# Two-layer encoder with differential attention, spatial gating and convolutional feed-forward

A Trainium2 kernel in raw Bass, and a series of changes to it. Each change is traced through the code, then its result is given.

The kernel runs two layers over two requests of 256 tokens, with one instruction stream per engine and hand-written semaphores between the streams. Weights arrive in 256-column slots that are split into a high and a low part, and the tensor engine adds three products per contraction step into banks 0 to 3. Attention is cut into 32 units per layer, one for each head, request and query tile. `logits` writes both maps of a unit into `map_banks` (PSUM banks 4 and 5) and posts `qk_done`; `softmax_in` on the vector engine reads them, adds the relative bias and posts `biased`. The exponentials, normalization, transpose and value product follow through further semaphores, interleaved with the projection matmuls of later slots.

## The inputs

The reference program's inputs, by name, type and shape:

~~~text
x_prompt: float32 [1, 256, 1024]
x_sample: float32 [1, 256, 1024]
rel_bias: float32 [32, 8]
g_mix: float32 [2, 1024]
w_in: float32 [2, 1024, 7168]
sgu_g: float32 [2, 1024]
sgu_w: float32 [2, 8, 128, 128]
sgu_b: float32 [2, 8, 128]
lam_qk: float32 [2, 4, 64]
sub_g: float32 [2, 128]
w_br: float32 [2, 2, 1024, 1024]
w_out: float32 [2, 1024, 1024]
g_ffn: float32 [2, 1024]
w_up: float32 [2, 1024, 5632]
conv_w: float32 [2, 3, 5632]
conv_b: float32 [2, 5632]
w_down: float32 [2, 2816, 1024]
g_final: float32 [1024]
~~~

## The kernel

This version passes the check below. Parts that the changes do not touch are left out, as marked.

~~~python
import math
import numpy as np
import concourse.bass as bass
from concourse import mybir
F32 = mybir.dt.float32
F32R = mybir.dt.float32r
ALU = mybir.AluOpType
ACT = mybir.ActivationFunctionType
AX = mybir.AxisListType
P = 128
D_MODEL = 1024
KT = D_MODEL // P
SEQ = 256
REQS = 2
N = REQS * SEQ
TOK = N // P
DEPTH = 2
HEADS = 8
GROUPS = 8
D_FF = 2816
FT = D_FF // P
CONV_W = 3
EPS = 1e-6
N_BUCKETS = 32
MAX_DIST = 128
ATTN_SCALE = 64 ** -0.5
CW = 256
PAIRS = D_MODEL // CW
FSLOT = D_FF // CW
DCH = [(0, 8), (8, 7), (15, 7)]
COL_U, COL_VA, COL_Q, COL_K, COL_VB, COL_GA, COL_GB = (D_MODEL * i for i in range(7))
S_R = 0
S_U = S_R + 4 * PAIRS
S_M1 = S_U + PAIRS
S_M2 = S_M1 + 2 * PAIRS
S_O = S_M2 + 2 * PAIRS
S_F = S_O + PAIRS
S_D = S_F + 2 * FSLOT
SLOTS = S_D + 3 * PAIRS
HALVES = 2 * SLOTS
EVACS = 2 * S_D + 2 * PAIRS
UNITS = 4 * HEADS
assert SLOTS % 2 == 0
def kd(s):
    s %= SLOTS
    return KD_BESIDE if 4 <= s < S_M1 else KD_FIRST if s < 4 else KD_REST
KD_FIRST, KD_BESIDE, KD_REST = 4, 1, 3
C_CONV = 0
C_NEXT = 4 * 2 * FT
C_FFN = C_NEXT + KT
C_FIRST = C_FFN + KT
C_SUB = C_FIRST + KT
C_ONE = C_SUB + 1
C_LAM = C_ONE + 1
C_SUBS = C_LAM + 1
NPAR = C_SUBS + 1
ROWS2 = C_ONE - P
def lam_init(layer):
    return 0.8 - 0.6 * math.exp(-0.3 * layer)
def bucket_onehot():
    f = np.float32
    half = N_BUCKETS // 2
    exact = half // 2
    rel = np.arange(-(SEQ - 1), SEQ)
    dist = np.abs(rel)
    big = exact + (np.log(np.maximum(dist, 1).astype(f) / f(exact)) / f(math.log(MAX_DIST / exact))
                   * f(half - exact)).astype(np.int32)
    bucket = np.where(rel > 0, half, 0) + np.where(dist < exact, dist, np.minimum(big, half - 1))
    return (bucket[None, :] == np.arange(N_BUCKETS)[:, None]).astype(f)
def encoder_kernel(nc, x_prompt, x_sample, rel_bias, g_mix, w_in, sgu_g, sgu_w, sgu_b, lam_qk, sub_g,
                   w_br, w_out, g_ffn, w_up, conv_w, conv_b, w_down, g_final, y_prompt, y_sample):
    onehot = nc.inline_tensor(bucket_onehot(), "bucket_onehot")
    x_spill = nc.dram_tensor("x_spill", [P, KT, N], F32, kind="Internal")
    bias_rows = nc.dram_tensor("bias_rows", [HEADS, P, 2 * SEQ], F32, kind="Internal")
    KB = 1024
    first_byte = -(-nc.sbuf_base // 64) * 64
    def sb(name, at_kb, shape, dt=F32):
        return nc.alloc_sbuf_tensor_at(name, shape, dt, offset=first_byte + int(at_kb * KB))
# ... lines 79 to 85 left out
    def small(name, shape):
        t = nc.alloc_sbuf_tensor_at(name, shape, F32, offset=first_byte + small_at[0])
        small_at[0] += -(-4 * math.prod(shape[1:]) // 32) * 32
        assert small_at[0] <= 87 * KB
        return t
# ... lines 91 to 119 left out
    bias_t = sb("bias_t", 167, [P, HEADS, 3 * P])
    logit = [sb(f"logit{i}", 179 + 2 * i, [P, 2, SEQ]) for i in range(2)]
    attn = [sb(f"attn{i}", 183 + i, [P, SEQ]) for i in range(2)]
    attn_t = [sb(f"attn_t{i}", 185 + 2 * i, [P, 2, SEQ]) for i in range(2)]
    head_o = sb("head_o", 189, [P, N])
    head_sq = sb("head_sq", 191, [P, N])
# ... lines 126 to 140 left out
    g_lo = sb("g_lo", 151, [P, FT, N], F32R)
    up = [sb(f"up{i}", 131 + 2 * i, [P, REQS, SEQ]) for i in range(2)]
    conv = [sb(f"conv{i}", 195 + 2 * i, [P, REQS, SEQ]) for i in range(2)]
    act = [sb(f"act{i}", 199 + 2 * i, [P, REQS, SEQ]) for i in range(2)]
    gated = [sb(f"gated{i}", 203 + 2 * i, [P, N]) for i in range(2)]
    x_tok = sb("x_tok", 103, [P, TOK, D_MODEL])
    par_rows = sb("par_rows", 151, [P, DEPTH, 2, P])
    lam_in = sb("lam_in", 153, [P, DEPTH, 4, 64])
    lam_pr = sb("lam_pr", 155, [P, DEPTH, 2, 64])
    buckets = sb("buckets", 157, [N_BUCKETS, 2 * SEQ - 1])
    table = sb("table", 159, [N_BUCKETS, HEADS])
    bias_v = sb("bias_v", 187, [HEADS, 2 * SEQ])
    gain_fin = sb("gain_fin", 199, [P, D_MODEL])
    y_tok = sb("y_tok", 151, [P, TOK, D_MODEL])
    bank = [nc.alloc_psum_tensor(f"bank{i}", [P, 512], F32) for i in range(4)]
    map_banks = nc.alloc_psum_tensor("map_banks", [P, 2, 512], F32)
    bank += [map_banks[:, m, :] for m in range(2)]
    bank += [nc.alloc_psum_tensor(f"bank{i}", [P, 512], F32) for i in (6, 7)]
    PAR_BANK = 4
    LOGIT, TRANS, HEAD = 4, 6, 7
    def f32(ap):
        return ap.bitcast(F32)
# ... lines 163 to 182 left out
    sguw_t, sguw_ok = sem("sguw_t"), sem("sguw_ok")
    qk_done, biased, max_ok, exp_ok = sem("qk_done"), sem("biased"), sem("max_ok"), sem("exp_ok")
    recip_ok, wt_ok, map1_ok, attn_ok = sem("recip_ok"), sem("wt_ok"), sem("map1_ok"), sem("attn_ok")
    trans_done, attn_t_ok, pv_done = sem("trans_done"), sem("attn_t_ok"), sem("pv_done")
# ... lines 187 to 201 left out
    Y_ORDER = range(TOK)
    Y_BANKS = (4, 5, 6, 0, 1)
    PAR_LOADS = 7
    SETUP_EVACS = KT
    def evac_n(l, e):
        return l * EVACS + (SETUP_EVACS + e + 1)
    def slot_evac(s, half):
        return 2 * s + half
    def down_evac(pair, half):
        return 2 * S_D + 2 * pair + half
    def proj_n(l, s, half, off=0):
        return l * HALVES + off + (2 * s + half + 1)
    def units(i):
        return i // 4, (i // 2) % 2, i % 2
# ... lines 216 to 218 left out
    def _(sp):
# ... lines 220 to 222 left out
        with sp.Fori(0, DEPTH) as l:
            def load(s, src, off=0, n=8):
                sp.wait_ge(lo_vector, l * SLOTS + off + (s + 1))
                sp.wait_ge(lo_pool, l * SLOTS + off + (s + 1))
                sp.dma_start(raw[s % 2][:, 0:n, :], src).then_inc(raw_in[s % 2], 16)
            def block_of(w, col, kt=(0, 8)):
                v = w[bass.ds(l, 1)].rearrange("a (t p) c -> p (a t) c", p=P)
                return v[:, kt[0]:kt[0] + kt[1], bass.ds(col, CW)]
            br = w_br.rearrange("l b k c -> l (b k) c")
            mixing_w = sgu_w[bass.ds(l, 1)].rearrange("a g t s -> t (a g) s")
            for p in range(PAIRS):
                for n, col in enumerate((COL_Q, COL_K, COL_VB, COL_VA)):
# ... lines 235 to 239 left out
                    if (p, n) == (1, 0):
                        sp.wait_ge(sguw_t, l * 2 + 2)
                        sp.wait_ge(bias_out, 16)
                        toeplitz = bass.AP(bias_rows, P - 1, [[2 * SEQ - 1, P], [2 * SEQ * P, HEADS], [1, 3 * P]])
                        sp.dma_start(bias_t[:, :, :], toeplitz).then_inc(bias_in, 16)
            with sp.Fori(0, PAIRS // 2) as j:
# ... lines 246 to 250 left out
            sbias_row = sgu_b[bass.ds(l, 1)].rearrange("a g t -> (a g t)").partition_broadcast(P)
            sp.wait_ge(qk_done, l * UNITS + UNITS)
            sp.dma_start(gain_b[:, :], gain_row)\
              .then_inc(sgu_in, 16)
# ... lines 255 to 308 left out
            def split(s, off=0, n=8):
                p_ = s % 2
                pool.wait_ge(hi_split, 2 * (l * SLOTS + off) + 2 * (s + 1))
                nc.gpsimd.tensor_tensor(w_lo[p_][:, kd(s):n, :], raw[p_][:, kd(s):n, :], f32(w_hi[p_][:, kd(s):n, :]),
                                        ALU.subtract).then_inc(lo_pool, 1)
# ... lines 314 to 343 left out
    def _(sc):
        def norm_operands(norm, m, ready, scale, first=False):
            sc.wait_ge(evacuated, ready)
            nc.scalar.activation(xg_hi[:, m, :], x_res[:, m, :], ACT.Identity, scale=scale).then_inc(xg_hi_ok, 1)
            if m >= 2:
                sc.wait_ge(sum_ok, norm * (KT - 1) + max(1, m - 2))
            elif not first:
                sc.wait_ge(sum_ok, norm * (KT - 1))
            nc.scalar.activation(sq[m % 2][:, :], x_res[:, m, :], ACT.Square).then_inc(sq_ok, 1)
        def split_slot(l, s, off=0, n=8, free=True):
            sc.wait_ge(raw_in[s % 2], (l * SLOTS + off) * 8 + 16 * (s // 2 + 1))
            if free:
                sc.wait_ge(proj_done, proj_n(l, s - 2, 1, 2 * off))
            nc.scalar.activation(w_hi[s % 2][:, 0:kd(s), :], raw[s % 2][:, 0:kd(s), :], ACT.Copy).then_inc(hi_split, 1)
            nc.scalar.activation(w_hi[s % 2][:, kd(s):n, :], raw[s % 2][:, kd(s):n, :], ACT.Copy).then_inc(hi_split, 1)
        def norm_rms(norm):
            sc.wait_ge(ss_done, norm + 1)
            nc.scalar.activation(ln_buf[:, :], bank[HEAD][:, :], ACT.Ln, scale=1.0 / D_MODEL, bias=eps[:, :])\
              .then_inc(log_ok, 1)
            sc.wait_ge(log_ok, norm + 1)
            nc.scalar.activation(rms[:, :], ln_buf[:, :], ACT.Exp, scale=-0.5).then_inc(rms_ok, 1)
# ... lines 365 to 391 left out
        sc.wait_ge(setup_c, 2 * DEPTH + 1)
        nc.scalar.dma_start(bias_rows.ap()[:, :, 0:2 * SEQ - 1],
                            bias_v[:, 0:2 * SEQ - 1].unsqueeze(1).to_broadcast([HEADS, P, 2 * SEQ - 1]))\
          .then_inc(bias_out, 16)
        with sc.Fori(0, DEPTH) as l:
            def split(s, off=0, n=8, free=True):
                split_slot(l, s, off, n, free)
            def qk_hi(p, o):
                h, t = 2 * p + o % 2, qk_f32[o % 2]
                sc.wait_ge(evacuated, evac_n(l, slot_evac(S_R + 4 * p + o // 2, o % 2)))
                if h >= 3:
                    sc.wait_ge(qk_done, l * UNITS + 4 * (h - 2))
                if (p, o) == (0, 3):
                    sc.wait_ge(spilled, l * 16 + 16)
                dst = (q_hi if o < 2 else k_hi)[h % 3]
                nc.scalar.activation(dst[:, :], t[:, :], ACT.Copy).then_inc(qk_hi_ok, 1)
            def exps(r, i):
                a = 8 * r + i
                sc.wait_ge(max_ok, l * UNITS + a + 1)
                for m in range(2):
                    nc.scalar.activation(logit[i % 2][:, m, :], logit[i % 2][:, m, :], ACT.Exp,
                                         bias=neg_max[i % 2][:, m:m + 1],
                                         accum_out=exp_sum[i % 2][:, m:m + 1]).then_inc(exp_ok, 1)
            def turned(r, i):
                a, j, (_h, _r, qt) = 8 * r + i, i // 2, units(i)
                sc.wait_ge(trans_done, l * UNITS + a + 1)
                if 4 * r + j >= 2 and qt == 0:
                    sc.wait_ge(pv_done, l * 16 + 4 * r + j - 1)
                nc.scalar.activation(attn_t[j % 2][:, :, qt * P:(qt + 1) * P],
                                     bank[TRANS][:, 0:2 * P].rearrange("p (k q) -> p k q", k=2), ACT.Copy)\
                  .then_inc(attn_t_ok, 1)
            def head_out(h):
                if h:
                    sc.wait_ge(yb_lo_ok, l * HEADS + h)
                sc.wait_ge(pv_done, l * 16 + 2 * h + 2)
                nc.scalar.activation(head_o[:, :], bank[HEAD][:, :], ACT.Copy).then_inc(head_o_ok, 1)
                sc.wait_ge(head_o_ok, l * HEADS + h + 1)
                nc.scalar.activation(head_sq[:, :], head_o[:, :], ACT.Square).then_inc(head_sq_ok, 1)
            def head_norm(h):
                sc.wait_ge(head_ss, l * HEADS + h + 1)
                nc.scalar.activation(head_rms[:, :], bank[HEAD][:, :], ACT.Ln, scale=1.0 / P, bias=eps[:, :])\
                  .then_inc(head_ln_ok, 1)
                sc.wait_ge(head_ln_ok, l * HEADS + h + 1)
                nc.scalar.activation(head_rms[:, :], head_rms[:, :], ACT.Exp, scale=-0.5).then_inc(head_rms_ok, 1)
            def head_hi(h):
                sc.wait_ge(head_y_ok, l * HEADS + h + 1)
                nc.scalar.activation(yb_hi[:, h, :], head_o[:, :], ACT.Copy).then_inc(yb_hi_ok, 1)
            def va_squares(p, half):
                sc.wait_ge(evacuated, evac_n(l, slot_evac(S_R + 4 * p + 3, half)))
                for t in (2 * half, 2 * half + 1):
                    n = 4 * p + t
                    if n:
                        sc.wait_ge(va_sq_ok, l * 16 + n)
                    nc.scalar.activation(junk[:, :], va[:, p, t, :], ACT.Square,
                                         accum_out=va_sq[:, t, p:p + 1]).then_inc(va_sq_ok, 1)
# ... lines 447 to 501 left out
            def sigmoid(s, off, half):
                sc.wait_ge(evacuated, evac_n(l, slot_evac(s, half)) + 2 * off)
                nc.scalar.activation(gate[half][:, :], gate[half][:, :], ACT.Sigmoid).then_inc(gate_ok, 1)
            def gating_hi(j, half):
                sc.wait_ge(mix_y_ok, l * 8 + j * 2 + (half + 1))
                nc.scalar.activation(ya_hi[:, bass.ds(2 * j + half, 1), :].rearrange("p a n -> p (a n)"),
                                     mix[half][:, :], ACT.Copy).then_inc(ya_hi_ok, 1)
# ... lines 509 to 541 left out
            def conv_centre(ab, i, half):
                sc.wait_ge(evacuated, evac_n(l, slot_evac(S_F + ab, half)) + 4 * i)
                if (ab, half) == (0, 0):
                    sc.wait_ge(conv_par_ok, l * FSLOT + i + 1)
                nc.scalar.activation(conv[half][:, :, :], up[half][:, :, :], ACT.Identity,
                                     bias=conv_par[:, 3, ab, half:half + 1],
                                     scale=conv_par[:, 1, ab, half:half + 1]).then_inc(conv1_ok, 1)
# ... lines 549 to 564 left out
            def gated_hi(i, half):
                sc.wait_ge(gated_ok, (l * FSLOT + i) * 2 + (half + 1))
                nc.scalar.activation(g_hi[:, bass.ds(2 * i + half, 1), :].rearrange("p a n -> p (a n)")
                                     if not isinstance(i, int) else g_hi[:, 2 * i + half, :],
                                     gated[half][:, :], ACT.Copy).then_inc(g_hi_ok, 1)
# ... lines 570 to 590 left out
    def _(ve):
# ... lines 592 to 594 left out
        def take_parameters(l):
            for b in range(2):
                ve.wait_ge(par_t, 2 * l + b + 1)
                n = P if b == 0 else ROWS2
                nc.vector.tensor_copy(par_all[:, l, b * P:b * P + n], bank[PAR_BANK + 2 * (l % 2) + b][:, 0:n])\
                  .then_inc(setup_c, 1)
        take_parameters(0)
        def split_x(norm, m, ready, gain):
            ve.wait_ge(evacuated, ready)
            ve.wait_ge(xg_hi_ok, norm * KT + (m + 1))
            nc.vector.scalar_tensor_tensor(xg_lo[:, m, :], x_res[:, m, :], gain, f32(xg_hi[:, m, :]),
                                           ALU.mult, ALU.subtract).then_inc(xg_lo_ok, 1)
        def copy_x(m):
            ve.wait_ge(setup_t, m + 1)
            nc.vector.tensor_copy(x_res[:, m, :], bank[m % 4][:, :]).then_inc(evacuated, 1)
# ... lines 610 to 624 left out
        for l in range(DEPTH):
            nc.vector.tensor_tensor(lam_pr[:, l], pairs[:, l, :, 0, :], pairs[:, l, :, 1, :], ALU.mult)\
              .then_inc(lam_pr_ok, 1)
        ve.wait_ge(lam_pr_ok, DEPTH)
        nc.vector.tensor_reduce(lam_s[:, :, :], lam_pr[:, :, :, :], AX.X, ALU.add).then_inc(lam_s_ok, 1)
        ve.wait_ge(lam_e_ok, 1)
        for l in range(DEPTH):
            nc.vector.tensor_tensor(lam_s[:, l, 0:1], lam_e[:, l, 1:2], lam_e[:, l, 0:1], ALU.subtract)\
              .then_inc(lam_ok, 1)
        ve.wait_ge(lam_ok, DEPTH)
        for l in range(DEPTH):
            nc.vector.tensor_scalar(par_all[:, l, C_LAM:C_LAM + 1], lam_s[:, l, 0:1], -lam_init(l), None, ALU.add)\
              .then_inc(lam_ok, 1)
        ve.wait_ge(setup_c, 2 * DEPTH)
        for l in range(DEPTH):
            nc.vector.tensor_scalar(par_all[:, l, C_SUBS:C_SUBS + 1], par_all[:, l, C_SUB:C_SUB + 1],
                                    1.0 - lam_init(l), None, ALU.mult).then_inc(lam_ok, 1)
        ve.wait_ge(setup_t, KT + 1)
        nc.vector.tensor_copy(bias_v[:, 0:2 * SEQ - 1], bank[4][0:HEADS, 0:2 * SEQ - 1]).then_inc(setup_c, 1)
        ve.wait_ge(lam_ok, 3 * DEPTH)
        with ve.Fori(0, DEPTH) as l:
            par_of_l = par_all[:, bass.ds(l, 1), :].rearrange("p a c -> p (a c)")
            ve.wait_ge(xg_lo_ok, l * 16 + 8)
            nc.vector.tensor_copy(par[:, :], par_of_l)\
              .then_inc(par_ok, 1)
            def split(s, off=0):
                p_ = s % 2
                ve.wait_ge(hi_split, 2 * (l * SLOTS + off) + (2 * s + 1))
                nc.vector.tensor_tensor(w_lo[p_][:, 0:kd(s), :], raw[p_][:, 0:kd(s), :], f32(w_hi[p_][:, 0:kd(s), :]),
                                        ALU.subtract).then_inc(lo_vector, 1)
            def qk_lo(p, o):
                h, t = 2 * p + o % 2, qk_f32[o % 2]
                hi, lo = ((q_hi, q_lo) if o < 2 else (k_hi, k_lo))
                ve.wait_ge(qk_hi_ok, l * 16 + 4 * p + (o + 1))
                nc.vector.tensor_tensor(lo[h % 3][:, :], t[:, :], f32(hi[h % 3][:, :]), ALU.subtract)\
                  .then_inc(qk_lo_vector, 1)
            def per_token(ap, t, n):
                return rms_col[:, t:t + 2].unsqueeze(2).to_broadcast([P, 2, n])
            def evac_round(p, n, half):
                s = S_R + 4 * p + n
                b = bank[2 * (s % 2) + half]
                ve.wait_ge(proj_done, proj_n(l, s, half))
                if n < 2:
                    if n == 0 and p == 0 and half == 0:
                        ve.wait_ge(rms_ok, 2 * l + 1)
                    if n or p:
                        ve.wait_ge(qk_lo_vector, l * 16 + 4 * p + (2 * n + half - 1))
                    nc.vector.tensor_tensor(qk_f32[half][:, :], b[:, :], rms[:, :], ALU.mult).then_inc(evacuated, 1)
                else:
                    t = 2 * half
                    if n == 2 and p == 0 and half == 0:
                        ve.wait_ge(rms_col_ok, l + 1)
                        ve.wait_ge(spilled, l * 16 + 16)
                    if n == 2 and p >= 2 and half == 0:
                        ve.wait_ge(pv_done, l * 16 + 4 * (p - 1))
                    dst = v_tok[p % 2][:, t:t + 2, :] if n == 2 else va[:, p, t:t + 2, :]
                    nc.vector.tensor_tensor(dst, b[:, :].rearrange("p (t c) -> p t c", t=2),
                                            per_token(rms_col, t, CW), ALU.mult).then_inc(evacuated, 1)
            def softmax_in(r, i):
                a, (hh, _r, qt) = 8 * r + i, units(i)
                if a == 0:
                    ve.wait_ge(bias_in, l * 16 + 16)
                ve.wait_ge(qk_done, l * UNITS + a + 1)
                head = 2 * r + hh
                rel = bias_t[:, head:head + 1, P - qt * P:P - qt * P + SEQ].to_broadcast([P, 2, SEQ])
                nc.vector.scalar_tensor_tensor(
                    logit[i % 2][:, :, :], map_banks[:, :, 0:SEQ],
                    ATTN_SCALE, rel, ALU.mult, ALU.add).then_inc(biased, 1)
                ve.wait_ge(biased, l * UNITS + a + 1)
                nc.vector.tensor_reduce(neg_max[i % 2][:, :], logit[i % 2][:, :, :], AX.X, ALU.max, negate=True)\
                  .then_inc(max_ok, 1)
            def softmax_out(r, i):
                a = 8 * r + i
                ve.wait_ge(exp_ok, l * 2 * UNITS + 2 * a + 2)
                nc.vector.reciprocal(map_wt[i % 2][:, :], exp_sum[i % 2][:, :]).then_inc(recip_ok, 1)
                ve.wait_ge(recip_ok, l * UNITS + a + 1)
                nc.vector.tensor_tensor(map_wt[i % 2][:, :], map_wt[i % 2][:, :], par[:, C_ONE:C_LAM + 1], ALU.mult)\
                  .then_inc(wt_ok, 1)
                ve.wait_ge(wt_ok, l * UNITS + a + 1)
                if a >= 2:
                    ve.wait_ge(trans_done, l * UNITS + a - 1)
                nc.vector.tensor_scalar(attn[i % 2][:, :], logit[i % 2][:, 1, :], map_wt[i % 2][:, 1:2], None,
                                        ALU.mult).then_inc(map1_ok, 1)
                ve.wait_ge(map1_ok, l * UNITS + a + 1)
                nc.vector.scalar_tensor_tensor(attn[i % 2][:, :], logit[i % 2][:, 0, :], map_wt[i % 2][:, 0:1],
                                               attn[i % 2][:, :], ALU.mult, ALU.add).then_inc(attn_ok, 1)
            def head_y_(h):
                if h:
                    ve.wait_ge(yb_lo_ok, l * HEADS + h)
                ve.wait_ge(head_rms_ok, l * HEADS + h + 1)
                nc.vector.scalar_tensor_tensor(head_o[:, :], head_o[:, :], par[:, C_SUBS:C_SUBS + 1],
                                               head_rms[:, :], ALU.mult, ALU.mult).then_inc(head_y_ok, 1)
            def head_lo(h):
                ve.wait_ge(yb_hi_ok, l * HEADS + h + 1)
                nc.vector.tensor_tensor(yb_lo[:, h, :], head_o[:, :], f32(yb_hi[:, h, :]), ALU.subtract)\
                  .then_inc(yb_lo_ok, 1)
            ve.wait_ge(par_ok, l + 1)
            for i in range(8):
                if i % 2 == 0:
                    split(i // 2 + 1)
                if 1 <= i <= 4:
                    qk_lo(0, i - 1)
                evac_round(0, i // 2, i % 2)
                if i == 2:
                    ve.wait_ge(rms_t, l + 1)
                    nc.vector.tensor_copy(rms_col[:, :], bank[HEAD][:, :].rearrange("p (t q) -> p t q", t=TOK)[:, :, 0])\
                      .then_inc(rms_col_ok, 1)
            for r in range(PAIRS):
                if r == 0:
                    softmax_in(0, 0)
                for i in range(8):
                    if i % 2 == 0:
                        split(4 * (r + 1) + i // 2 + 1)
                    softmax_out(r, i)
                    if i + 1 < 8:
                        softmax_in(r, i + 1)
                    elif r + 1 < PAIRS:
                        softmax_in(r + 1, 0)
                    if i == 7:
                        head_y_(2 * r)
                    if r and i == 0:
                        head_lo(2 * r - 2)
                    if r and i == 4:
                        head_y_(2 * r - 1)
                    if r and i == 5:
                        head_lo(2 * r - 1)
                    if r + 1 < PAIRS:
                        if 1 <= i <= 4:
                            qk_lo(r + 1, i - 1)
                        evac_round(r + 1, i // 2, i % 2)
                    else:
                        s, half = S_U + i // 2, i % 2
                        ve.wait_ge(proj_done, proj_n(l, s, half))
# ... lines 758 to 764 left out
                def tile(t, half):
                    return t[:, bass.ds(2 * j + half, 1), :].rearrange("p a n -> p (a n)")
# ... lines 767 to 806 left out
                def tile(t, half):
                    return t[:, bass.ds(2 * j + half, 1), :].rearrange("p a n -> p (a n)")
# ... lines 809 to 836 left out
            def mlp(i):
# ... lines 838 to 842 left out
                def count(ab, half):
                    return (l * FSLOT + i) * 4 + 2 * ab + half + 1
                def evacuate(ab, half):
                    if ab:
                        ve.wait_ge(conv2_ok, count(ab, half) - 2)
                    ve.wait_ge(proj_done, proj_n(l, S_F + ab, half, 4 * i))
                    nc.vector.tensor_tensor(up[half][:, :, :].rearrange("p r n -> p (r n)"), bank[2 * ab + half][:, :],
                                            rms[:, :], ALU.mult).then_inc(evacuated, 1)
                def convolve(ab, half):
                    c, u, k = conv[half], up[half], count(ab, half)
                    ve.wait_ge(conv1_ok, k)
                    nc.vector.scalar_tensor_tensor(c[:, :, 1:SEQ], u[:, :, 0:SEQ - 1], conv_par[:, 0, ab, half:half + 1],
                                                   c[:, :, 1:SEQ], ALU.mult, ALU.add).then_inc(conv0_ok, 1)
                    ve.wait_ge(conv0_ok, k)
                    nc.vector.scalar_tensor_tensor(c[:, :, 0:SEQ - 1], u[:, :, 1:SEQ], conv_par[:, 2, ab, half:half + 1],
                                                   c[:, :, 0:SEQ - 1], ALU.mult, ALU.add).then_inc(conv2_ok, 1)
                    if ab:
                        ve.wait_ge(conv2_ok, k)
# ... lines 861 to 880 left out
            def gated_lo(i, half):
                def tile(t):
                    return t[:, 2 * i + half, :] if isinstance(i, int) else \
                        t[:, bass.ds(2 * i + half, 1), :].rearrange("p a n -> p (a n)")
                ve.wait_ge(g_hi_ok, (l * FSLOT + i) * 2 + (half + 1))
                nc.vector.tensor_tensor(tile(g_lo), gated[half][:, :], f32(tile(g_hi)), ALU.subtract)\
                  .then_inc(g_lo_ok, 1)
# ... lines 888 to 910 left out
        for t in Y_ORDER[0::2]:
            nc.vector.tensor_scalar(y_tok[:, t, :], y_tok[:, t, :], rms_col[:, t:t + 1], None, ALU.mult)\
              .then_inc(y_ok[0], 1)
    @block.tensor
    def _(pe):
        pe.wait_ge(ident_ok, 2)
        pe.wait_ge(consts, 2)
        def turn_parameters(l):
            pe.wait_ge(par_in[l], 16 * PAR_LOADS)
            for b in range(2):
                n = P if b == 0 else ROWS2
                nc.tensor.transpose(bank[PAR_BANK + 2 * (l % 2) + b][:, 0:n], par_rows[0:n, l, b, :], ident[0:n, 0:n])\
                  .then_inc(par_t, 1)
        turn_parameters(0)
        pe.wait_ge(x_in, 32)
        for m in range(KT):
            if m >= 4:
                pe.wait_ge(evacuated, m - 3)
            for t in range(TOK):
                last = nc.tensor.transpose(bank[m % 4][:, t * P:(t + 1) * P], x_tok[:, t, m * P:(m + 1) * P], ident[:, :])
            last.then_inc(setup_t, 1)
        for l in range(1, DEPTH):
            if l >= 2:
                pe.wait_ge(setup_c, 2 * l - 2)
            turn_parameters(l)
        pe.wait_ge(table_in, 32)
        pe.wait_ge(setup_c, 1)
        nc.tensor.matmul(bank[4][0:HEADS, 0:2 * SEQ - 1], table[:, :], buckets[:, :], start=True, stop=True)\
          .then_inc(setup_t, 1)
        with pe.Fori(0, DEPTH) as l:
            def split_ready(s, off=0):
                pe.wait_ge(lo_vector, l * SLOTS + off + (s + 3))
            def split_ready_rest(s, off=0):
                pe.wait_ge(lo_pool, l * SLOTS + off + (s + 3))
            def product(out, s, half, x_hi, x_lo, kt, k0=0, first=True, last=True, before_k=None, k_pool=None):
                cols, w = slice(half * P, (half + 1) * P), s % 2
                for k in range(kt):
                    if k == kd(s) and k_pool is not None:
                        k_pool()
                    if before_k is not None:
                        before_k(k)
                    a = k0 + k
                    nc.tensor.matmul(out, w_hi[w][:, k, cols], x_hi[:, a, :], start=first and k == 0, stop=False)
                    nc.tensor.matmul(out, w_hi[w][:, k, cols], x_lo[:, a, :], start=False, stop=False)
                    mm = nc.tensor.matmul(out, w_lo[w][:, k, cols], x_hi[:, a, :], start=False,
                                          stop=last and k == kt - 1)
                return mm
            def bank_free(s, half, off=0):
                if s >= 2:
                    pe.wait_ge(evacuated, evac_n(l, slot_evac(s - 2, half)) + 2 * off)
                else:
                    pe.wait_ge(evacuated, evac_n(l, 2 * s + half - 4))
            def feature_half(s, half, x_hi, x_lo, off=0, before_k=None):
                w = s % 2
                if half == 0:
                    split_ready(s, off)
                bank_free(s, half, off)
                product(bank[2 * w + half][:, :], s, half, x_hi, x_lo, KT, before_k=before_k,
                        k_pool=(lambda: split_ready_rest(s, off)) if half == 0 else None).then_inc(proj_done, 1)
            def token_half(s, half):
                w = s % 2
                if half == 0:
                    split_ready(s)
                bank_free(s, half)
                for a in range(2):
                    t = slice((2 * half + a) * P, (2 * half + a + 1) * P)
                    out = bank[2 * w + half][:, a * CW:(a + 1) * CW]
                    for k in range(KT):
                        if k == kd(s) and half == 0 and a == 0:
                            split_ready_rest(s)
                        nc.tensor.matmul(out, xg_hi[:, k, t], w_hi[w][:, k, :], start=k == 0, stop=False)
                        nc.tensor.matmul(out, xg_lo[:, k, t], w_hi[w][:, k, :], start=False, stop=False)
                        mm = nc.tensor.matmul(out, xg_hi[:, k, t], w_lo[w][:, k, :], start=False, stop=k == KT - 1)
                mm.then_inc(proj_done, 1)
            def sum_partitions(norm):
                pe.wait_ge(sum_ok, (norm + 1) * (KT - 1))
                nc.tensor.matmul(bank[HEAD][:, :], ones[:, :], sq_sum[:, :], start=True, stop=True).then_inc(ss_done, 1)
            def logits(r, i):
                a, (hh, req, qt) = 8 * r + i, units(i)
                h = (2 * r + hh) % 3
                if i == 0:
                    pe.wait_ge(qk_lo_vector, l * 16 + 4 * r + 4)
                    if r == 0:
                        pe.wait_ge(sguw_ok, l * 2 + 2)
                if a:
                    pe.wait_ge(biased, l * UNITS + a)
                q0 = req * SEQ + qt * P
                for n, (q_part, k_part) in enumerate(((q_hi, k_hi), (q_lo, k_hi), (q_hi, k_lo))):
                    for m in range(2):
                        rows = slice(64 * m, 64 * m + 64)
                        mm = nc.tensor.matmul(map_banks[:, m, 0:SEQ],
                                              q_part[h][rows, q0:q0 + P], k_part[h][rows, req * SEQ:(req + 1) * SEQ],
                                              start=n == 0, stop=n == 2)
                mm.then_inc(qk_done, 1)
            def turn(r, i):
                a = 8 * r + i
                pe.wait_ge(attn_ok, l * UNITS + a + 1)
                if a:
                    pe.wait_ge(attn_t_ok, l * UNITS + a)
                for kt in range(2):
                    mm = nc.tensor.transpose(bank[TRANS][:, kt * P:(kt + 1) * P], attn[i % 2][:, kt * P:(kt + 1) * P],
                                             ident[:, :])
                mm.then_inc(trans_done, 1)
            def values(r, j):
                hh, req, st, n = j // 2, j % 2, r % 2, 4 * r + j
                pe.wait_ge(attn_t_ok, l * UNITS + 2 * n + 2)
                if j == 0:
                    pe.wait_ge(evacuated, evac_n(l, slot_evac(S_R + 4 * r + 2, 1)))
                if req == 0 and n:
                    pe.wait_ge(head_ln_ok, l * HEADS + n // 2)
                for kt in range(2):
                    mm = nc.tensor.matmul(bank[HEAD][:, req * SEQ:(req + 1) * SEQ],
                                          v_tok[st][:, 2 * req + kt, hh * P:(hh + 1) * P], attn_t[j % 2][:, kt, :],
                                          start=kt == 0, stop=kt == 1)
                mm.then_inc(pv_done, 1)
            def head_sum(h):
                pe.wait_ge(head_sq_ok, l * HEADS + h + 1)
                nc.tensor.matmul(bank[HEAD][:, :], ones[:, :], head_sq[:, :], start=True, stop=True).then_inc(head_ss, 1)
            def x_ready(norm):
                return lambda k: pe.wait_ge(xg_lo_ok, norm * KT + (k + 1))
            for n in range(4):
                for half in range(2):
                    if n < 2:
                        feature_half(S_R + n, half, xg_hi, xg_lo,
                                     before_k=x_ready(2 * l) if n + half == 0 else None)
                    else:
                        token_half(S_R + n, half)
                    if n == 0 and half == 1:
                        pe.wait_ge(par_ok, l + 1)
                        sum_partitions(2 * l)
                    if n == 1 and half == 0:
                        pe.wait_ge(rms_ok, 2 * l + 1)
                        for t in range(TOK):
                            mm = nc.tensor.transpose(bank[HEAD][:, t * P:(t + 1) * P], rms[:, t * P:(t + 1) * P], ident[:, :])
                        mm.then_inc(rms_t, 1)
                    if n == 2 and half == 0:
                        pe.wait_ge(sguw_in, l * 16 + 16)
                        for g in range(GROUPS):
                            mm = nc.tensor.transpose(bank[LOGIT + g // 4][:, (g % 4) * P:(g % 4 + 1) * P], sgu_raw[:, g, :],
                                                     ident[:, :])
                            if g % 4 == 3:
                                mm.then_inc(sguw_t, 1)
            pe.wait_ge(rms_col_ok, l + 1)
            logits(0, 0)
            logits(0, 1)
            for r in range(PAIRS):
                for i in range(8):
                    n, half = i // 2, i % 2
                    s = S_R + 4 * (r + 1) + n
                    if n < 2 or r == PAIRS - 1:
                        feature_half(s, half, xg_hi, xg_lo)
                    else:
                        token_half(s, half)
                    if i:
                        turn(r, i - 1)
                    elif r:
                        turn(r - 1, 7)
                    if i in (3, 5, 7):
                        values(r, (i - 3) // 2)
                    if i == 1 and r:
                        values(r - 1, 3)
                    if i == 2 and r:
                        head_sum(2 * r - 1)
                    if i == 6:
                        head_sum(2 * r)
                    if i + 2 < 8:
                        logits(r, i + 2)
                    elif r + 1 < PAIRS:
                        logits(r + 1, i - 6)
            def mixing(j):
                pe.wait_ge(va_n_ok, l * 16 + 4 * j + 4)
                for half in range(2):
                    for n in range(TOK):
                        mm = nc.tensor.matmul(bank[LOGIT + half][:, n * P:(n + 1) * P], va_n[:, n, half * P:(half + 1) * P],
                                              sgu_t[:, bass.ds(2 * j + half, 1), :].rearrange("p a t -> p (a t)"),
                                              start=True, stop=True)
                    mm.then_inc(mixed, 1)
            feature_half(S_M1, 0, xg_hi, xg_lo)
            turn(PAIRS - 1, 7)
            feature_half(S_M1, 1, xg_hi, xg_lo)
            values(PAIRS - 1, 3)
            mixing(0)
            head_sum(HEADS - 1)
            feature_half(S_M1 + 1, 0, yb_hi, yb_lo,
                         before_k=lambda k: pe.wait_ge(yb_lo_ok, l * HEADS + (k + 1)))
            feature_half(S_M1 + 1, 1, yb_hi, yb_lo)
            with pe.Fori(1, PAIRS) as j:
                feature_half(S_M1, 0, xg_hi, xg_lo, 2 * j)
                feature_half(S_M1, 1, xg_hi, xg_lo, 2 * j)
                mixing(j)
                feature_half(S_M1 + 1, 0, yb_hi, yb_lo, 2 * j)
                feature_half(S_M1 + 1, 1, yb_hi, yb_lo, 2 * j)
            with pe.Fori(0, PAIRS) as j:
                feature_half(S_M2, 0, xg_hi, xg_lo, 2 * j)
                feature_half(S_M2, 1, xg_hi, xg_lo, 2 * j)
                pe.wait_ge(ya_lo_ok, l * 8 + 8)
                feature_half(S_M2 + 1, 0, ya_hi, ya_lo, 2 * j)
                feature_half(S_M2 + 1, 1, ya_hi, ya_lo, 2 * j)
            for half in range(2):
                feature_half(S_O, half, m_hi, m_lo,
                             before_k=(lambda k: pe.wait_ge(m_lo_ok, l * 8 + (k + 1))) if half == 0 else None)
            for half in range(2):
                feature_half(S_O + 1, half, m_hi, m_lo)
            for n in range(2, PAIRS):
                for half in range(2):
                    feature_half(S_O + n, half, m_hi, m_lo)
            feature_half(S_F, 0, xg_hi, xg_lo, before_k=x_ready(2 * l + 1))
            feature_half(S_F, 1, xg_hi, xg_lo)
            sum_partitions(2 * l + 1)
            for half in range(2):
                feature_half(S_F + 1, half, xg_hi, xg_lo)
            with pe.Fori(1, FSLOT) as i:
                for n in range(2):
                    for half in range(2):
                        feature_half(S_F + n, half, xg_hi, xg_lo, 2 * i)
            with pe.Fori(0, PAIRS // 2) as jj:
                for jn in range(2):
                    for c, (k0, n) in enumerate(DCH):
                        s = S_D + 3 * jn + c
                        split_ready(s, 6 * jj)
                        for half in range(2):
                            if c == 0:
                                if jn == 0:
                                    pe.wait_ge(evacuated, evac_n(l, slot_evac(S_D - 2, half)) + jj * 4)
                                else:
                                    pe.wait_ge(evacuated, evac_n(l, slot_evac(S_D - 1, half)) + jj * 4)
                            if half == 0:
                                pe.wait_ge(g_lo_ok, l * FT + (k0 + n))
                            product(bank[2 * jn + half][:, :], s, half, g_hi, g_lo, n, k0, first=c == 0, last=c == 2,
                                    k_pool=(lambda: split_ready_rest(s, 6 * jj)) if half == 0 else None)\
                                .then_inc(proj_done, 1)
        for m in range(KT):
            if m == 6:
                pe.wait_ge(sum_ok, (2 * DEPTH + 1) * (KT - 1))
                for t in range(TOK):
                    mm = nc.tensor.matmul(bank[HEAD][:, t * P:(t + 1) * P], sq_sum[:, t * P:(t + 1) * P], ones[:, :],
                                          start=True, stop=True)
                mm.then_inc(ss_done, 1)
            pe.wait_ge(evacuated, SETUP_EVACS + (DEPTH - 1) * EVACS + down_evac(m // 2, m % 2) + 1)
            if m >= 5:
                pe.wait_ge(y_tok_ok, m - 4)
            for t in range(TOK):
                mm = nc.tensor.transpose(bank[Y_BANKS[m % 5]][:, t * P:(t + 1) * P], x_res[:, m, t * P:(t + 1) * P],
                                         ident[:, :])
            mm.then_inc(y_t, 1)
    block.__exit__(None, None, None)
_INS = ["x_prompt", "x_sample", "rel_bias", "g_mix", "w_in", "sgu_g", "sgu_w", "sgu_b", "lam_qk", "sub_g",
        "w_br", "w_out", "g_ffn", "w_up", "conv_w", "conv_b", "w_down", "g_final"]
_OUTS = [((1, SEQ, D_MODEL), "float32"), ((1, SEQ, D_MODEL), "float32")]
def kernel(**inputs):
# ... lines 1161 to 1164 left out
    for name in _INS:
        a = np.ascontiguousarray(inputs[name])
        arrays[f"in_{name}"] = a
        args.append(nc.dram_tensor(f"in_{name}", a.shape, mybir.dt.from_np(a.dtype), kind="ExternalInput").ap())
    for i, (shape, dtype) in enumerate(_OUTS):
        args.append(nc.dram_tensor(f"out_{i}", shape, mybir.dt.from_np(np.dtype(dtype)), kind="ExternalOutput").ap())
# ... lines 1171 to 1174 left out
~~~

## The check

Each version is built for the chip and then run in the instruction-level simulator with its race detector on. The run must end, and the outputs must be finite and agree with the reference within bounds. A version can fail by a data race (a PSUM bank conflict among them), a semaphore race, a deadlock, NaN or inf, wrong values, a read of memory that it has not written, or a refusal by the build. The simulator fills memory that was never written with NaN and refuses most reads of bytes that still belong to an earlier tile.

## Change 1, to the kernel above

~~~diff
--- before.py
+++ after.py
@@ -688,7 +688,7 @@
                 head = 2 * r + hh
                 rel = bias_t[:, head:head + 1, P - qt * P:P - qt * P + SEQ].to_broadcast([P, 2, SEQ])
                 nc.vector.scalar_tensor_tensor(
-                    logit[i % 2][:, :, :], map_banks[:, :, 0:SEQ],
+                    logit[i % 2][:, :, :], map_banks[:, :, (i % 2) * SEQ:(i % 2 + 1) * SEQ],
                     ATTN_SCALE, rel, ALU.mult, ALU.add).then_inc(biased, 1)
                 ve.wait_ge(biased, l * UNITS + a + 1)
                 nc.vector.tensor_reduce(neg_max[i % 2][:, :], logit[i % 2][:, :, :], AX.X, ALU.max, negate=True)\
@@ -998,7 +998,7 @@
                 for n, (q_part, k_part) in enumerate(((q_hi, k_hi), (q_lo, k_hi), (q_hi, k_lo))):
                     for m in range(2):
                         rows = slice(64 * m, 64 * m + 64)
-                        mm = nc.tensor.matmul(map_banks[:, m, 0:SEQ],
+                        mm = nc.tensor.matmul(map_banks[:, m, (i % 2) * SEQ:(i % 2 + 1) * SEQ],
                                               q_part[h][rows, q0:q0 + P], k_part[h][rows, req * SEQ:(req + 1) * SEQ],
                                               start=n == 0, stop=n == 2)
                 mm.then_inc(qk_done, 1)
~~~

The change moves both the `logits` matmul output and the `softmax_in` read of `map_banks` from the first `SEQ` columns to the half of each bank picked by `i % 2`. Two things are to be checked: whether `logits` and `softmax_in` name the same half for every unit, and whether the second halves of those banks are free of other live data whenever `logits` writes them.

`logits(r, i)` writes columns `(i % 2) * SEQ:(i % 2 + 1) * SEQ` of each bank, and `softmax_in(r, i)` reads through the same expression. Units are numbered `a = 8 * r + i`, 0 to 31, and 8 is even, so even units use columns 0–255 and odd units 256–511 on both sides. The sixth matmul of a unit brings `qk_done` to `l * UNITS + a + 1`, the count its reader waits for.

The `sgu_raw` transposes fill all 512 columns of both banks, but they precede `logits(0, 0)`, which waits for `sguw_ok` at `l * 2 + 2`. `mixing(0)` follows `turn(PAIRS - 1, 7)`, whose `attn_ok` wait covers unit 31 and so its read. Between units, `pe.wait_ge(biased, l * UNITS + a)` puts every earlier read before the next write to either bank. `start=n == 0` clears written bits across the bank and leaves data alone, as the Trainium skill's "PSUM — Partial Sum Buffer" states, and no unread logits remain by then. Neither half holds other live data.

Verdict: it passes the check.

Result: the version passed the check.

## Change 2, on top of change 1

~~~diff
--- before.py
+++ after.py
@@ -992,8 +992,8 @@
                     pe.wait_ge(qk_lo_vector, l * 16 + 4 * r + 4)
                     if r == 0:
                         pe.wait_ge(sguw_ok, l * 2 + 2)
-                if a:
-                    pe.wait_ge(biased, l * UNITS + a)
+                if a >= 2:
+                    pe.wait_ge(biased, l * UNITS + a - 1)
                 q0 = req * SEQ + qt * P
                 for n, (q_part, k_part) in enumerate(((q_hi, k_hi), (q_lo, k_hi), (q_hi, k_lo))):
                     for m in range(2):
~~~

The change lets `logits` start a unit once `biased` counts the unit two before it, instead of the one just before it. Two things are to be checked: whether `softmax_in` has finished with a half of `map_banks` before `logits` writes that half again, and whether tensor writes and vector reads of one `map_banks` bank are kept from happening at the same time.

Unit `a` writes half `a % 2`, whose previous occupant is unit `a - 2`. The wait `pe.wait_ge(biased, l * UNITS + a - 1)` counts the reads of units 0 to `a - 2`, so no half is overwritten before it is read. Units 0 and 1 have no predecessor within the layer. By columns, the first place holds.

Both halves lie in the same banks, however. `logits(0, 0)` and `logits(0, 1)` stand next to each other on the tensor engine. For unit 1, `i` is 1 and `a >= 2` is false, so the call has no wait at all. Unit 0's last matmul raises `qk_done` to 1, which releases `softmax_in(0, 0)` to read columns 0–255 of banks 4 and 5 on 128 partitions. Unit 1's six matmuls meanwhile write columns 256–511 of those banks, and no semaphore orders them against that read.

The Trainium skill's "PSUM — Partial Sum Buffer" says that two engines on one bank and quadrant collide even at disjoint columns. This is a data race.

Verdict: it fails with a data race.

Result: the version failed with a data race.

~~~text
PsumBankConflict: PSUM bank conflict (core 0): DVE READ(map_banks) and the earlier PE WRITE(map_banks) both use PSUM bank 4, partitions 0-31, and nothing orders them: the earlier instruction is PE instruction #349 and engine DVE is only synchronized with PE instructions through #344. Two engines may not access one 2048-byte PSUM bank within the same 32-partition quadrant at the same time, reads included and whether or not their bytes overlap (here partitions 0-127 on PE and 0-127 on DVE): the bank is one single-ported RAM per partition and the hardware does not arbitrate. On trn2 the NEFF runs to completion and NRT reports TRAINIUM_NC_ERROR_TYPE_PSUM_COLLISION (NRT_EXEC_COMPLETED_WITH_ERR, code 1004), a colliding read can return corrupted data and a colliding Activation or DVE write is mostly dropped; measured for every pairing of a PE write, an Activation read or write and a DVE read or write in one block, clean across quadrants and across banks. Order the two with a semaphore wait, or put them on different banks. (neuron-cc's scheduler fences such pairs, in a pass concourse does not run; Tile serializes the accesses to each PSUM bank.)
[cut]
~~~

## Change 3, to the kernel above

~~~diff
--- before.py
+++ after.py
@@ -998,7 +998,7 @@
                 for n, (q_part, k_part) in enumerate(((q_hi, k_hi), (q_lo, k_hi), (q_hi, k_lo))):
                     for m in range(2):
                         rows = slice(64 * m, 64 * m + 64)
-                        mm = nc.tensor.matmul(map_banks[:, m, 0:SEQ],
+                        mm = nc.tensor.matmul(map_banks[:, m, (i % 2) * SEQ:(i % 2 + 1) * SEQ],
                                               q_part[h][rows, q0:q0 + P], k_part[h][rows, req * SEQ:(req + 1) * SEQ],
                                               start=n == 0, stop=n == 2)
                 mm.then_inc(qk_done, 1)
~~~

The change makes `logits` write each unit to the half of `map_banks` picked by `i % 2`, while `softmax_in` keeps reading columns `0:SEQ`. Two things are to be checked: whether the columns that `softmax_in` reads hold the logits of the unit counted by `qk_done`, and whether the `biased` wait still orders each write of a bank after the previous unit's read.

`softmax_in` for unit `a` waits for `qk_done` at `l * UNITS + a + 1` and then reads columns 0–255. Even units were written there and are read correctly. An odd unit was written to columns 256–511, so the read of columns 0–255 finds what unit `a - 1` left. The odd unit's `start=n == 0` clears written bits over the bank but leaves that data in place.

`logits` for unit `a + 1` waits for `biased` at `l * UNITS + a + 1`, which includes the read of unit `a`. Every bank write therefore follows the previous read, with no collision, and the odd unit's read always returns unit `a - 1` whole.

`units(i)` gives units `a - 1` and `a` the same head and request, with `qt` 0 and 1. Query rows 128–255 thus get the scores of rows 0–127, combined with the `rel` slice for `qt` 1. That affects 16 of 32 units in each layer, in every head, so the values are finite and wrong.

Verdict: it gives wrong values.

Result: the version gave wrong values.

~~~text
output 0 (1, 256, 1024): relative error 7.978e-01 (under 2e-2 is asked for); farthest at (0, 174, 837): 4.147887706756592 for -10.336477279663086
output 1 (1, 256, 1024): relative error 7.901e-01 (under 2e-2 is asked for); farthest at (0, 220, 963): -3.642683267593384 for 11.286033630371094
~~~

## Change 4, to the kernel above

~~~diff
--- before.py
+++ after.py
@@ -1073,10 +1073,10 @@
                         head_sum(2 * r - 1)
                     if i == 6:
                         head_sum(2 * r)
-                    if i + 2 < 8:
-                        logits(r, i + 2)
+                    if i + 1 < 8:
+                        logits(r, i + 1)
                     elif r + 1 < PAIRS:
-                        logits(r + 1, i - 6)
+                        logits(r + 1, 0)
             def mixing(j):
                 pe.wait_ge(va_n_ok, l * 16 + 4 * j + 4)
                 for half in range(2):
~~~

The change makes the round loop on the tensor engine call `logits` for the unit one ahead of `i` rather than two ahead. Two things are to be checked: whether each unit is issued exactly once per layer, so that `qk_done` matches the counts its waiters use, and whether the `biased` wait in `logits` keeps its matmuls off `map_banks` columns that `softmax_in` is still reading.

Before the rounds the tensor engine calls `logits(0, 0)` and `logits(0, 1)`. In round 0 at `i` 0 the new line calls `logits(r, i + 1)`, which is `logits(0, 1)` again. Later trips issue units 2 to 31 once each, so a layer has 33 calls and 33 posts of `qk_done` for `UNITS` of 32.

The first `logits(0, 1)` brings `qk_done` to 2, which is all that `softmax_in(0, 1)` waits for. After the 24 matmuls of one `feature_half`, the repeated call waits only for `biased` at `l * UNITS + 1`, the read of unit 0. It then rewrites columns 0–255 of banks 4 and 5, and nothing orders it after the vector engine's read of unit 1 from the same columns. The first product even overwrites finished logits with a partial sum. That is a data race on `map_banks`.

The extra post also lets `softmax_in(0, 2)` pass its count of 3 before unit 2 is written, but the clash at unit 1 comes earlier in both streams.

Verdict: it fails with a data race.

Result: the version failed with a data race.

~~~text
PsumBankConflict: PSUM bank conflict (core 0): DVE READ(map_banks) and the earlier PE WRITE(map_banks) both use PSUM bank 4, partitions 0-31, and nothing orders them: the earlier instruction is PE instruction #379 and engine DVE is only synchronized with PE instructions through #350. Two engines may not access one 2048-byte PSUM bank within the same 32-partition quadrant at the same time, reads included and whether or not their bytes overlap (here partitions 0-127 on PE and 0-127 on DVE): the bank is one single-ported RAM per partition and the hardware does not arbitrate. On trn2 the NEFF runs to completion and NRT reports TRAINIUM_NC_ERROR_TYPE_PSUM_COLLISION (NRT_EXEC_COMPLETED_WITH_ERR, code 1004), a colliding read can return corrupted data and a colliding Activation or DVE write is mostly dropped; measured for every pairing of a PE write, an Activation read or write and a DVE read or write in one block, clean across quadrants and across banks. Order the two with a semaphore wait, or put them on different banks. (neuron-cc's scheduler fences such pairs, in a pass concourse does not run; Tile serializes the accesses to each PSUM bank.)
[cut]
~~~
